# A change to a kernel

A Trainium2 kernel in raw Bass. Each change is traced through the code before it is run; then its result is given, and at the end why.

## The inputs

From the reference program:

~~~python
D_MODEL = 1024
BATCH = 1
SEQ = 256
DEPTH = 1
DEC_BATCH = 8
DEC_SEQ = 4
PAST_LEN = 1024
PAGE_SIZE = 128
MLA_HEADS = 8
MLA_NOPE = 64
MLA_ROPE = 32
MLA_V = 64
Q_LORA = 384
KV_LORA = 256
MLA_SCALE = (MLA_NOPE + MLA_ROPE) ** -0.5
DSA_HEADS = 8
DSA_KV_HEADS = 2
DSA_HEAD_DIM = 64
DSA_SCALE = DSA_HEAD_DIM ** -0.5
IDX_HEADS = 8
IDX_DIM = 64
IDX_ROPE = 32
IDX_TOPK_MAX = 256
IDX_W_SCALE = (IDX_HEADS * IDX_DIM) ** -0.5
REL_BUCKETS = 32
REL_MAX_DIST = 128
PEER_HEADS = 8
PEER_NKEYS = 128
PEER_EXPERTS = PEER_NKEYS * PEER_NKEYS
PEER_QDIM = 256
PEER_HALF = PEER_QDIM // 2
PEER_TOPK = 16
PEER_CHUNK = 256
ROPE_THETA = 10000.0
NORM_EPS = 1e-6
Q_BLOCK = 128
SPLITS = (Q_LORA, KV_LORA, MLA_ROPE, DSA_HEADS * DSA_HEAD_DIM, DSA_KV_HEADS * DSA_HEAD_DIM,
          DSA_KV_HEADS * DSA_HEAD_DIM, IDX_HEADS * IDX_DIM, IDX_DIM, IDX_HEADS)
D_IN = sum(SPLITS)
MIX_WIDTH = MLA_HEADS * MLA_V + DSA_HEADS * DSA_HEAD_DIM
kernel_name = 'hybrid_mla_dsa_peer_step'
~~~

The reference program's inputs, by name, type and shape:

~~~text
x_prompt: float32 [1, 256, 1024]
x_sample: float32 [8, 4, 1024]
cache_ckv: float32 [1, 80, 128, 256]
cache_krope: float32 [1, 80, 128, 32]
cache_k: float32 [1, 80, 128, 2, 64]
cache_v: float32 [1, 80, 128, 2, 64]
cache_kidx: float32 [1, 80, 128, 64]
page_table: int32 [8, 8]
rel_bias: float32 [32, 8]
g_attn: float32 [1, 1024]
w_in: float32 [1, 1024, 2024]
g_q: float32 [1, 384]
w_uq: float32 [1, 384, 768]
g_kv: float32 [1, 256]
w_uk: float32 [1, 256, 8, 64]
w_uv: float32 [1, 256, 8, 64]
w_out: float32 [1, 1024, 1024]
g_ffn: float32 [1, 1024]
w_pq: float32 [1, 1024, 2048]
peer_keys: float32 [1, 8, 2, 128, 128]
peer_u: float32 [1, 16384, 1024]
peer_v: float32 [1, 16384, 1024]
g_final: float32 [1024]
~~~

## The kernel

This version passes the check below. Parts that the changes do not touch are left out, as marked.

~~~python
import math
from contextlib import ExitStack
import numpy as np
import concourse.bass as bass
from concourse import mybir
F32 = mybir.dt.float32
U32 = mybir.dt.uint32
I32 = mybir.dt.int32
ALU = mybir.AluOpType
ACT = mybir.ActivationFunctionType
AX = mybir.AxisListType
DM, SEQ, NB, NT, PAST, PAGE = 1024, 256, 8, 4, 1024, 128
NPG = PAST // PAGE
NH, NOPE, ROPE, VD = 8, 64, 32, 64
# ... lines 15 to 25 left out
KEYS, EXPERTS, PTOP = 128, 128 * 128, 16
P = [128, 128, NB * NT]
# ... lines 28 to 33 left out
SK = PAST + NB * NT
UC = [(0, 512), (512, 512), (1024, NB * NT)]
NEG = -1e30
TAKEN = -3e38
GU = 1156
WD = 383
# ... lines 40 to 50 stand in the diff
SLOTS = [128, 128, 32]
BASE = [sum(SLOTS[:t]) for t in range(3)]
FRONT = 5 * W_IN + 4 * W_HEADS + 8 * W_PQ + sum(CHOOSE)
SHARES = [0, FRONT + 12 + 10 * W_PROMPT, FRONT + 2 * (NB + 1) + 2 * NB * sum(W_MID.values()) + 9 * W_IN]
def free(ap, *dims):
    return bass.AP(ap.tensor, ap.offset, [list(ap.ap[0])] + [list(d) for d in dims])
def build(nc, inp, cst, out, scr_d, scr_s):
    ctx = ExitStack()
    with ctx:
        def sb(name, shape, dt=F32):
            return ctx.enter_context(nc.sbuf_tensor(name, shape, dt))
        def sem(name):
# ... lines 63 to 69 stand in the diff
        g_ffn = sb("g_ffn_sb", [128, DM])
        g_fin = sb("g_fin_sb", [128, DM])
        g_q = sb("g_q_sb", [128, QL])
        g_kv = sb("g_kv_sb", [128, KVL])
        newmask = sb("newmask", [32, NB, 32])
        newmask_i = sb("newmask_i", [32, 32])
# ... lines 76 to 82 stand in the diff
        keys_t = sb("keys_t", [128, 16, KEYS])
# ... lines 84 to 91 stand in the diff
        v_nat = sb("v_nat", [128, 3, 128])
# ... lines 93 to 104 stand in the diff
        wflat = sb("wring", [128, NW * 8 * CW])
        wring = [wflat[:, i * 8 * CW:(i + 1) * 8 * CW].rearrange("p (k c) -> p k c", c=CW) for i in range(NW)]
        zflat = sb("z", [128, 2048])
        z = zflat[:, 0:DIN]
# ... lines 109 to 121 stand in the diff
        def carve(base, at, parts, *shape):
            n = int(np.prod(shape))
            a = base[0:parts, at:at + n]
            if len(shape) == 1:
                return a
            names = "abc"[:len(shape)]
            return a.rearrange(f"p ({' '.join(names)}) -> p {' '.join(names)}", **dict(zip(names[1:], shape[1:])))
        def region(name, parts, *shape):
            used[0] += int(np.prod(shape))
# ... lines 131 to 137 stand in the diff
        q_rope = region("q_rope", 128, NH * ROPE)
        qb_pairs = relu[0]
        cqn = region("cqn", 128, QL)
        kk = region("kk", 128, QKD)
        rope_a = region("rope_a", 128, NH, 32)
        rope_b = region("rope_b", 128, NH, 32)
        qq = region("qq", 128, NH, QKD)
        p_t = [xt_f[:, i * 512:(i + 1) * 512] for i in range(2)]
# ... lines 146 to 148 left out
        nat_k = [f[:, 0:1024].rearrange("p (b c) -> p b c", c=128) for f in pages_f]
        nat_v = [f[:, 1024:2048].rearrange("p (b c) -> p b c", c=128) for f in pages_f]
        nat_r = [carve(mix_f, 256 * (i + 1), 128, NPG, ROPE) for i in range(3)]
# ... lines 152 to 162 stand in the diff
        qq_s = qq_t[:, 0:2, :].rearrange("p h n -> p (h n)").rearrange("p (b q) -> p b q", q=32)
        o_s = carve(xt_f, 0, 128, 2, NH, 32)
        qblk = carve(xt_f, 512, 128, NB, 32)
        used[0] = 0
        sc = region("sc", 128, 4, KEYS)
        sv = region("sv", 128, 16, PTOP)
        si = region("si", 128, 16, PTOP)
        si_u = region("si_u", 128, 16, PTOP).bitcast(U32)
        cv = region("cv", 128, NH, PTOP)
        ci = region("ci", 128, NH, PTOP).bitcast(U32)
        ca = region("ca", 128, NH, PTOP).bitcast(U32)
        ea = region("ea", 128, NH * PTOP)
        eb = region("eb", 128, NH * PTOP)
        eu = region("eu", 128, NH * PTOP).bitcast(U32)
        gt = region("gt", 128, NH, PTOP)
        cands = [f.rearrange("p (h c) -> p h c", h=NH) for f in (v_ring_f[:, 0:2048], zflat[:, :], zflat[:, :])]
        hot = ql_f[:, :].rearrange("p (s c) -> p s c", c=16)
        rows_f = rows[:, :, :].rearrange("p a b -> p (a b)")
        setup_at = [0]
        def setup_buf(name, parts, *shape):
            setup_at[0] += int(np.prod(shape))
            return carve(rows_f, setup_at[0] - int(np.prod(shape)), parts, *shape)
# ... lines 185 to 192 left out
        acc = ctx.enter_context(nc.psum_tensor("acc", [128, DM], F32))
        banks = [ctx.enter_context(nc.psum_tensor(f"bank{i}", [128, 512], F32)) for i in range(NRING)]
        bank_full = [sem(f"bank{i}_full") for i in range(NRING)]
        bank_free = [sem(f"bank{i}_free") for i in range(NRING)]
# ... lines 197 to 213 left out
        class Signal:
            def __init__(self, name, steps, unit=1):
                self.sem, self.unit, self.sent = sem(name), unit, 0
                self.at = {k: i + 1 for i, k in enumerate(steps)}
            def send(self, ins, step):
                self.sent += 1
                assert self.at[step] == self.sent, (self.at, step)
                ins.then_inc(self.sem, self.unit)
            def wait(self, eng, step):
                eng.wait_ge(self.sem, self.at[step] * self.unit)
        tiles = [0, 1, 2]
        first_in = sem("first_consts_in")
        consts_in = sem("consts_in")
        setup_in = sem("setup_in")
        small_w_in = sem("small_w_in")
        x_in = [sem(f"x{t}_in") for t in tiles]
        y_out = sem("y_stored")
        w_in_slot = [sem(f"w_slot{i}_in") for i in range(NW)]
        CHUNKS = [(t, w, c) for t in tiles for w, n in (("in", 8), ("out", 4), ("pq", 8)) for c in range(n)]
        W_DMAS = {"in": 1, "out": 3, "pq": 1}
        page_ids_in = sem("page_ids_in")
        idx_in = [sem(f"index_pages{b}_in") for b in range(NB)]
        lat_in = [sem(f"latent_pages{i}_in") for i in range(3)]
        kv_in = [sem(f"kv_pages{i}_in") for i in range(3)]
        lat_used = Signal("latent_pages_used", range(NB))
        kv_used = Signal("kv_pages_used", range(NB))
        scr_d_out, scr_s_out, bias_in = sem("scratch_d_out"), sem("scratch_s_out"), sem("bias_in")
        stored_z = sem("stored_z")
        met = sem("met")
# ... lines 243 to 246 left out
        HG = [NH * P[1] * (t + 1) // 512 for t in (0, 1)]
# ... lines 248 to 255 left out
        xn2_ready = Signal("xn2_ready", tiles)
# ... lines 257 to 262 left out
        slots_ready = Signal("slots_ready", tiles)
        chain_v, chain_a = sem("vector_chain"), sem("scalar_chain")
        links = {"v": 0, "a": 0}
        meetings = {}
        def link(eng, ins):
            k, s = {id(nc.vector): ("v", chain_v), id(nc.scalar): ("a", chain_a)}[id(eng)]
            links[k] += 1
            ins.then_inc(s, 1)
            eng.wait_ge(s, links[k])
        def chunk_count(n):
            return 16 * sum(W_DMAS[CHUNKS[m][1]] for m in range(n % NW, n + 1, NW))
        def meet(eng):
            meetings[id(eng)] = meetings.get(id(eng), 0) + 1
            eng.drain().then_inc(met, 1)
# ... lines 277 to 284 stand in the diff
            return 0 if t == 1 else W_IN
        handovers = {}
        class Experts:
            def __init__(self, name, slot, lag):
                self.slot, self.lag, self.done, self.n = slot, lag, 0, 0
                self.log = handovers[name] = []
            def front(self, t):
                self.t, self.weight = t, 0
            def share(self, w):
                if self.t == 0:
                    return
                self.weight += w
                self.log.append((self.t, w))
                assert self.weight <= SHARES[self.t], (self.t, self.weight)
                until = BASE[self.t - 1] + SLOTS[self.t - 1] * self.weight // SHARES[self.t] - self.lag
                while self.n < until:
                    self.slot(self.t - 1, self.n)
                    self.n += 1
            def rest(self, t):
                while self.n < BASE[t] + SLOTS[t]:
                    self.slot(t, self.n)
                    self.n += 1
        block = ctx.enter_context(nc.Block())
        T = nc.tensor
        V = nc.vector
        A = nc.scalar
        def mm(o, l, r, start=True, stop=True):
            return T.matmul(o, lhsT=l, rhs=r, start=start, stop=stop, skip_group_check=True)
        def tr(o, i):
            return T.transpose(o, i, ident[0:i.shape[0], 0:i.shape[0]])
        @block.tensor
        def _(pe):
            pe.wait_ge(first_in, FIRST_IN)
            def set_up():
# ... lines 319 to 330 left out
                relb_ready.wait(pe, 0)
                for h in range(NH):
                    b = take(pe, ("bias_d", h))
                    full(mm(b[:, 0:WD], relb_x[:, h, :], hot_u[:, GU - 384:GU - 384 + WD]), ("bias_d", h))
                for c in range(3):
                    w = min(512, WS - 512 * c)
                    b = take(pe, ("bias_s", c))
# ... lines 338 to 361 stand in the diff
                    full(i, (what, t, c))
            def chunk_wait(key):
                n = CHUNKS.index(key)
                pe.wait_ge(w_in_slot[n % NW], chunk_count(n))
                return wring[n % NW]
            def heads_part(t):
                n, r0 = P[t], ROW0[t]
                post_ready.wait(pe, t)
# ... lines 370 to 384 left out
                for c in range(2):
                    b = take(pe, ("q", t, c))
                    for k in range(3):
                        i = mm(b[0:n, 0:384], cq_t[:, k, 0:n], w_uq[:, k, c * 384:(c + 1) * 384], k == 0, k == 2)
                    full(i, ("q", t, c))
                share(W_HEADS)
                qrope_ready.wait(pe, t)
# ... lines 392 to 402 left out
                for u in range(4):
                    b = take(pe, ("ql", t, u))
                    q, j = u // 2, u % 2
                    for m in range(2):
                        for c in range(2):
                            i = mm(b[:, (2 * c + m) * n:(2 * c + m + 1) * n],
                                   uk_t[j * 64:j * 64 + 64, 2 * q + m, c * 128:(c + 1) * 128],
                                   qn_t[j * 64:j * 64 + 64, 2 * q + m, 0:n])
                    full(i, ("ql", t, u))
                share(W_HEADS)
            def values_up(t):
                n = P[t]
                b = take(pe, ("uv", t))
                for h in range(NH):
                    for c in range(2):
                        i = mm(b[(h % 2) * 64:(h % 2) * 64 + 64, (h // 2) * n:(h // 2 + 1) * n],
                               w_uv[:, c, h * VD:(h + 1) * VD], (o_t if t < 2 else o_s)[:, c, h, 0:n], c == 0, c == 1)
                full(i, ("uv", t))
            def prompt(t):
# ... lines 422 to 425 left out
                for g in range(HG[t]):
                    b = take(pe, ("idx", t, g))
                    for j in range(hp):
                        i = mm(b[:, j * nk:(j + 1) * nk], qq_t[0:IDX, g * hp + j, :], kk_t[0:IDX, 0:nk])
# ... lines 430 to 447 left out
                def probs(kind, g):
                    probs_ready.wait(pe, (kind, t, g))
# ... lines 450 to 471 left out
                sel_ready.wait(pe, t)
# ... lines 473 to 489 left out
            def sample():
                r0 = ROW0[2]
                new = slice(r0, r0 + 32)
                def transposed(kind, b):
                    if kind == "m":
                        pe.wait_ge(lat_in[b % 3], 32 * (b // 3 + 1) * NPG)
# ... lines 496 to 507 left out
                    else:
                        if kind == "i":
                            pe.wait_ge(idx_in[b], 16 * NPG)
                        else:
                            pe.wait_ge(kv_in[b % 3], 32 * (b // 3 + 1) * NPG)
# ... lines 513 to 537 left out
                def turn(kind, b):
                    probs_ready.wait(pe, (kind, b))
# ... lines 540 to 554 left out
                wexp_ready.wait(pe, 0)
# ... lines 556 to 577 left out
                for kind in "md":
                    if kind == "d":
                        sel_ready.wait(pe, 2)
# ... lines 581 to 606 left out
            for t in tiles:
                n = P[t]
                experts.front(t)
                meet(pe)
                xn_ready.wait(pe, t)
# ... lines 612 to 630 left out
                xn2_ready.wait(pe, t)
# ... lines 632 to 634 left out
                for c in range(4):
                    b = take(pe, ("pq", c, t))
                    for half in range(2):
                        w = chunk_wait((t, "pq", 2 * c + half))
                        for j in range(2):
                            q = 2 * half + j
                            for k in range(8):
                                i = mm(b[:, q * n:(q + 1) * n], w[:, k, j * 128:(j + 1) * 128], xt[t][:, k, 0:n],
                                       k == 0, k == 7)
                        if half == 0:
                            w_even_used.send(i, (t, "pq", 2 * c))
# ... lines 646 to 650 left out
                    for j in range(4):
                        i = mm(b[0:n, j * 128:(j + 1) * 128], qp_t[c % 2][:, j, 0:n], keys_t[:, 4 * c + j, :])
# ... lines 653 to 655 left out
                if t:
                    experts.rest(t - 1)
            experts.rest(2)
        @block.scalar
        def _(act):
            def copy(name, o, i, last=True):
                c = A.activation(o, i, ACT.Copy)
                if last:
                    drained(c, name)
            def set_up():
# ... lines 666 to 672 left out
                    b = ready(act, ("bias_d", h))
                    copy(("bias_d", h), gd[:, h, :], b[:, 0:WD])
                for c in range(3):
# ... lines 676 to 695 stand in the diff
                square_ready.wait(act, step)
                root_ready.send(A.activation(s, s, ACT.Sqrt), step)
            def split(a, m, n):
                return a.rearrange("p (a b) -> p a b", a=m)[:, :, 0:n]
            def x_evac(what, t):
                for c in range(2):
                    b = ready(act, (what, t, c))
                    copy((what, t, c), xt[t][:, 4 * c:4 * c + 4, :], split(b[:, 0:4 * P[t]], 4, P[t]))
            def heads_part(t):
                n, r0 = P[t], ROW0[t]
                b = ready(act, ("cq", t))
                copy(("cq", t), cq_t[:, :, 0:n], split(b[:, 0:3 * n], 3, n))
# ... lines 708 to 723 left out
                copy(("qn", t), qn_t[:, :, 0:n], split(b[:, 0:4 * n], 4, n))
                for c in range(2):
# ... lines 726 to 728 left out
                    else:
                        copy(("qq", t, c), free(qq_s[:, 0, 16 * c:16 * c + 1], (NT, 4), (32, NB), (1, NT)),
                             free(b[0:QKD, 0:1], (32, 4), (NT, NB), (1, NT)))
                share(W_HEADS)
                for u in range(4):
# ... lines 734 to 738 left out
                    else:
                        for c in range(2):
                            copy(("ql", t, u), free(ql_s[:, c, 0, NT * h:NT * h + 1], (2 * NT, 2), (32, NB), (1, NT)),
                                 free(b[:, 64 * c:64 * c + 1], (32, 2), (NT, NB), (1, NT)), c == 1)
                share(W_HEADS)
            def prompt(t):
# ... lines 745 to 747 left out
                for g in range(HG[t]):
                    b = ready(act, ("idx", t, g))
                    if g >= 2:
                        relu_used.wait(act, (t, g - 2))
                    drained(A.activation(relu[g % 2][:, :], b[:, :], ACT.Relu), ("idx", t, g))
# ... lines 753 to 756 left out
                def exps(kind, g):
                    logits_sb.wait(act, (kind, t, g))
                    for j in range(hp):
                        s = s_b[g % 2][:, j * nk:(j + 1) * nk]
                        i = A.activation(s, s, ACT.Exp, bias=small[:, 32 + 8 * (g % 2) + j:33 + 8 * (g % 2) + j],
                                         accum_out=small[:, 48 + 8 * (g % 2) + j:49 + 8 * (g % 2) + j])
# ... lines 763 to 793 left out
            def sample():
# ... lines 795 to 816 left out
                def exps(kind, b):
                    logits_sb.wait(act, (kind, b))
# ... lines 819 to 857 left out
            def gate_exps(t):
                n = P[t]
                gate_sub.wait(act, t)
                gate_exp.send(A.activation(gt[0:n, :, :], gt[0:n, :, :], ACT.Exp), t)
            for t in tiles:
                n = P[t]
                experts.front(t)
# ... lines 865 to 904 left out
                if t:
                    experts.rest(t - 1)
                    root(("y", t - 1))
            experts.rest(2)
# ... lines 909 to 921 stand in the diff
                n = src.shape[0]
                a = small[0:n, col:col + 1]
                link(V, V.tensor_tensor_reduce(out=junk, in0=src, in1=src, scale=1.0, scalar=0.0, op0=ALU.mult,
                                               op1=ALU.add, accum_out=a))
                return V.tensor_scalar(a, a, 1.0 / width, EPS, ALU.mult, ALU.add)
            def norm(src, gain, o, col):
                a = small[0:src.shape[0], col:col + 1]
                return V.scalar_tensor_tensor(out=o, in0=src, scalar=a, in1=gain, op0=ALU.mult, op1=ALU.mult)
            def rms(src, gain, o, step, sig, t):
                square_ready.send(mean_square(src, DM, 4, o), step)
                root_ready.wait(dve, step)
                a = small[0:src.shape[0], 4:5]
                link(V, V.reciprocal(a, a))
                sig.send(norm(src, gain, o, 4), t)
                sig.wait(dve, t)
            def rope(t, src, heads, stride, o, o_stride):
                n = P[t]
                cc = free(ropet[0:n, t, 0:1], (0, heads), (1, 32))
                for half in range(2):
                    other = src.offset + 16 * (1 - half)
                    V.tensor_tensor(rope_b[0:n, 0:heads, 16 * half:16 * half + 16],
                                    bass.AP(src.tensor, other, [list(src.ap[0]), [stride, heads], [1, 16]]),
                                    free(ropet[0:n, t, 32 + 16 * half:33 + 16 * half], (0, heads), (1, 16)), ALU.mult)
                link(V, V.tensor_tensor(rope_a[0:n, 0:heads, :], free(src, (stride, heads), (1, 32)), cc, ALU.mult))
                return V.tensor_tensor(free(o, (o_stride, heads), (1, 32)), rope_a[0:n, 0:heads, :],
                                       rope_b[0:n, 0:heads, :], ALU.add)
            def post(t):
                n, zt = P[t], z
                if t == 0:
                    dve.wait_ge(setup_in, SETUP_IN)
                    V.tensor_copy(relb_x[:, :, :], free(relb[:, 0:1], (1, NH), (0, 128)))
                    relb_ready.send(V.tensor_copy(relb_s[:, :, :], free(relb[:, 0:1], (1, NH), (0, NT))), 0)
                    dve.wait_ge(consts_in, CONSTS_IN)
                read_done(dve, ("z", 3, t))
                link(V, V.tensor_copy(v_nat[0:n, t, :], zt[0:n, O_VB:O_VB + 128]))
                z_q, z_kv = zt[0:n, O_CQ:O_CQ + QL], zt[0:n, O_CKV:O_CKV + KVL]
                mean_square(z_q, QL, 0, cqn[0:n, :])
                square_ready.send(mean_square(z_kv, KVL, 1, ckv_nat[0:n, t, :]), ("z", t))
                root_ready.wait(dve, ("z", t))
                link(V, V.reciprocal(small[0:n, 0:2], small[0:n, 0:2]))
                norm(z_q, g_q[0:n, :], cqn[0:n, :], 0)
                norm(z_kv, g_kv[0:n, :], ckv_nat[0:n, t, :], 1)
                link(V, rope(t, zt[0:n, O_KR:O_KR + 1], 1, 32, kk[0:n, IDX:IDX + 1], 32))
                link(V, rope(t, zt[0:n, O_KI:O_KI + 1], 1, 32, kk[0:n, 0:1], 32))
                V.tensor_copy(kk[0:n, 32:IDX], zt[0:n, O_KI + 32:O_KI + IDX])
                V.tensor_scalar(small[0:n, 16:24], zt[0:n, O_WI:O_WI + NH], IDX_W, None, ALU.mult)
                for r in range(HR):
                    V.tensor_copy(free(qb_pairs[0:n, r * 128:r * 128 + 1], (64, 2), (1, 64)),
                                  free(zt[0:n, O_QB + r * HD:O_QB + r * HD + 1], (HR * HD, 2), (1, HD)))
                link(V, rope(t, zt[0:n, O_QI:O_QI + 1], NH, IDX, qq[0:n, 0, 0:1], QKD))
                post_ready.send(V.tensor_copy(qq[0:n, :, 32:IDX],
                                              free(zt[0:n, O_QI + 32:O_QI + 33], (IDX, NH), (1, 32))), t)
                post_ready.wait(dve, t)
                share(W_HEADS)
                read_done(dve, ("q", t, 1))
                qrope_ready.send(rope(t, q_rope[0:n, 0:1], NH, ROPE, qq[0:n, 0, IDX:IDX + 1], QKD), t)
                for i in range(3):
                    share(W_HEADS)
            def normalise(key, s, width, heads, n, c):
                exps_ready.wait(dve, key)
                rec = small[0:n, 64 + c:64 + c + heads]
                link(V, V.reciprocal(rec, small[0:n, 48 + c:48 + c + heads]))
                if heads == 1:
                    i = V.tensor_scalar(s, s, rec, None, ALU.mult)
                else:
                    v = s.rearrange("p (a b) -> p a b", a=heads)
                    i = V.tensor_tensor(v, v, free(rec, (1, heads), (0, width)), ALU.mult)
                probs_ready.send(i, key)
            def prompt(t):
# ... lines 991 to 994 left out
                for g in range(HG[t]):
                    read_done(dve, ("idx", t, g))
                    for j in range(hp):
# ... lines 998 to 1003 left out
                        else:
                            relu_used.send(i, (t, g))
                            relu_used.wait(dve, (t, g))
                    share(1)
                src = iscore[:, 0:nk]
                for r in range(TOPK_P // 8):
# ... lines 1010 to 1012 left out
                    src = iwork[:, 0:nk]
# ... lines 1014 to 1045 left out
            def sample():
# ... lines 1047 to 1094 left out
                def rounds():
                    for r in range(TOPK_S // 8 // NB):
                        link(V, V.max(small[0:32, 24:32], i_s))
                        link(V, V.match_replace(out=i_s, in_to_replace=small[0:32, 24:32], in_values=i_s, imm_value=TAKEN))
                for kind in "md":
# ... lines 1100 to 1108 left out
                    if kind == "m":
                        link(V, V.tensor_scalar(i_s, i_s, TAKEN, -NEG, ALU.is_equal, ALU.mult))
                        sel_ready.send(V.tensor_scalar(i_s, i_s, NEG, None, ALU.add), 2)
            def top16(score, work, values, index, last=None, pause=lambda: None):
# ... lines 1113 to 1115 left out
                link(V, i)
# ... lines 1117 to 1123 left out
                else:
                    link(V, i)
# ... lines 1126 to 1128 left out
                link(V, i)
# ... lines 1130 to 1132 left out
                link(V, i)
                pause()
            def choose(t):
                n, cand = P[t], cands[t]
# ... lines 1137 to 1140 left out
                link(V, V.tensor_tensor(cand[0:n, :, :].rearrange("p h (a b) -> p h a b", a=16),
                                        free(sv[0:n, 0, 0:1], (32, NH), (1, 16), (0, 16)),
                                        free(sv[0:n, 1, 0:1], (32, NH), (0, 16), (1, 16)), ALU.add))
# ... lines 1144 to 1147 left out
                gate_sub.send(V.tensor_tensor(gt[0:n, :, :], cv[0:n, :, :], free(cv[0:n, 0, 0:1], (PTOP, NH), (0, PTOP)),
                                              ALU.subtract), t)
                V.tensor_copy(si[0:n, :, :], si_u[0:n, :, :])
                for half, (op, imm, e) in enumerate(((ALU.logical_shift_right, 4, ea), (ALU.bitwise_and, 15, eb))):
                    link(V, V.tensor_scalar(ca[0:n, :, :], ci[0:n, :, :], imm, None, op))
                    link(V, V.tensor_tensor(hot[0:n, :, :], free(ca[0:n, 0, 0:1], (1, NH * PTOP), (0, 16)),
                                            free(iota16[0:n, 0:1], (0, NH * PTOP), (1, 16)), ALU.is_equal))
                    pause()
                    hv = free(hot[0:n, 0, 0:1], (256, NH), (16, PTOP), (1, 16))
# ... lines 1157 to 1189 stand in the diff
                meet(dve)
                dve.wait_ge(x_in[t], 16)
                if t == 0:
                    dve.wait_ge(first_in, FIRST_IN)
                rms(x[t][0:n, :], g_attn[0:n, :], z[0:n, 0:DM], ("x", t), xn_ready, t)
                if t == 1:
                    choose(0)
                share(w_in_weight(t))
                for c in range(4):
                    share(w_in_weight(t))
                    share(w_in_weight(t))
                meet(dve)
                post(t)
                if t < 2:
                    prompt(t)
                else:
                    meet(dve)
                    sample()
                meet(dve)
                for c in range(2):
                    share(W_IN)
                    b = ready(dve, ("wo", c, t))
                    h = x[t][0:n, c * 512:(c + 1) * 512]
                    drained(V.tensor_tensor(h, h, b[0:n, :], ALU.add), ("wo", c, t))
                    share(W_IN)
                for c in range(2):
# ... lines 1216 to 1222 stand in the diff
                    share(W_PQ)
                    b = ready(dve, ("sc", c, t))
                    top16([b[0:n, j * 128:(j + 1) * 128] for j in range(4)], [sc[0:n, j, :] for j in range(4)],
                          [sv[0:n, 4 * c + j, :] for j in range(4)], [si_u[0:n, 4 * c + j, :] for j in range(4)],
                          ("sc", c, t))
# ... lines 1228 to 1233 stand in the diff
            assert handovers["PE"] == handovers["Activation"] == handovers["DVE"]
            for t in (1, 2):
                assert sum(w for u, w in handovers["DVE"] if u == t) == SHARES[t], (t, sum(w for u, w in handovers["DVE"] if u == t))
        @block.gpsimd
        def _(pool):
# ... lines 1239 to 1246 left out
            for h in range(NH):
                nc.gpsimd.dma_start(bias_s[h * NT:(h + 1) * NT, 0:PAST + NT],
                                    bass.AP(scr_s.tensor, h * NT * WS + NT - 1, [[WS - 1, NT], [1, PAST + NT]])
                                    ).then_inc(bias_in, 16)
            for t in tiles:
                slots_ready.wait(pool, t)
                for j in range(SLOTS[t]):
                    n = BASE[t] + j
                    if n >= RU:
                        pool.wait_ge(dots_done, n - RU + 1)
                    nc.gpsimd.indirect_dma_start(
# ... lines 1258 to 1264 stand in the diff
        @block.sync
        def _(sp):
            def load(o, i, s):
                sp.dma_start(o, i).then_inc(s, 16)
            def bcast(src, n):
                return bass.AP(src.tensor, src.offset, [[0, 128], [1, n]])
# ... lines 1271 to 1277 stand in the diff
                     (g_kv[:, :], bcast(inp["g_kv"], KVL)), (newmask[:, :, :], cst["newmask"]),
                     (newmask_i[:, :], cst["newmask_i"]), (rep[:, :, :], cst["rep"]), (rowsum[:, :, :], cst["rowsum"]),
                     (ones[:, :], cst["ones"]),
                     (w_uq[:, :, :], inp["w_uq"][0].rearrange("(k p) n -> p k n", p=128)),
                     (w_uv[:, :, :], inp["w_uv"][0].rearrange("(k p) h v -> p k (h v)", p=128))]
            early.append((g_fin[:, :], bcast(inp["g_final"], DM)))
            assert 16 * len(early) == CONSTS_IN
            setup = [(relb[:, :], inp["rel_bias"]), (hot_u[:, :], cst["hot"]),
# ... lines 1286 to 1302 left out
            def chunk_used(n):
                t, w, c = CHUNKS[n]
                if c % 2 == 0:
                    w_even_used.wait(sp, CHUNKS[n])
                else:
                    ready(sp, ({"in": "z", "out": "wo", "pq": "pq"}[w], c // 2, t))
            page_of = []
            def chunks(t, w, first, last, ids=0):
                for c in range(first, last):
# ... lines 1312 to 1315 left out
                    for i in range(len(page_of), len(page_of) + ids):
                        page_of.append(sp.value_load(page_sb[0:1, i:i + 1], min_val=0,
                                                     max_val=inp["cache_k"].shape[1] - 1))
            def store_rows(t):
                n, zt = P[t], z
                post_ready.wait(sp, t)
                for name, src in (("ckv", ckv_nat[0:n, t, :]), ("kr", kk[0:n, IDX:QKD]), ("k", zt[0:n, O_KB:O_KB + 128]),
                                  ("v", zt[0:n, O_VB:O_VB + 128]), ("ki", kk[0:n, 0:IDX])):
                    o = out[name + "_p"][t * 128:(t + 1) * 128, :] if t < 2 else out[name + "_s"]
                    sp.dma_start(o, src).then_inc(stored_z, 16)
            def pages(which, b):
# ... lines 1327 to 1330 left out
                def move(p, pg):
                    for o, table in moves:
# ... lines 1333 to 1335 left out
                        sp.dma_start(o[:, bass.ds(p, 1), :].rearrange("p a c -> p (a c)"),
                                     tb[bass.ds(pg, 1), :, :].rearrange("a p c -> p (a c)")).then_inc(arrived, 16)
                if b < PRELOADED:
                    for p in range(NPG):
                        move(p, page_of[b * NPG + p])
                else:
                    with sp.Fori(0, NPG) as p:
                        move(p, sp.value_load(page_sb[0:1, bass.ds(p + b * NPG, 1)], min_val=0,
                                              max_val=inp["cache_k"].shape[1] - 1))
# ... lines 1345 to 1351 stand in the diff
            for o, i in early:
                load(o, i, consts_in)
            load(page_sb[:, :], inp["page_table"].rearrange("(o b) p -> o (b p)", o=1), page_ids_in)
            load(x[1][:, :], inp["x_prompt"][0, 128:256, :], x_in[1])
            chunks(0, "in", 2, 8)
            for t in (0, 1):
# ... lines 1358 to 1360 left out
                if t == 1:
                    sp.wait_ge(page_ids_in, 16)
                chunks(t, "pq", 0, 8, t * PRELOADED)
                chunks(t + 1, "in", 0, 2)
                if t == 1:
                    output(0)
                    load(x[2][0:P[2], :], inp["x_sample"].rearrange("b t d -> (b t) d"), x_in[2])
                chunks(t + 1, "in", 2, 8)
            store_rows(2)
            ready(sp, ("z", 3, 2))
            for b in range(2):
                pages("index", b)
            sp.wait_ge(stored_z, 240)
            ready(sp, ("kv", 2))
            pages("lat", 0)
            for b in range(2, NB):
                pages("index", b)
            for b in range(1, NB):
                if b < 3:
                    ready(sp, ("pi", NB // 2 * b - 1, 1))
                else:
                    lat_used.wait(sp, b - 3)
                pages("lat", b)
            for b in range(NB):
                if b < 3:
                    lat_used.wait(sp, max(a for a in range(NB) if a % 3 == b))
                else:
                    kv_used.wait(sp, b - 3)
                pages("kv", b)
            for c in (1, 0):
                kv_used.wait(sp, max(a for a in range(NB) if a % 3 == c + 1))
# ... lines 1392 to 1396 left out
            sp.wait_ge(y_out, 48)
            sp.wait_ge(stored_z, 240)
def shape_constants():
    f = np.float32
    pos = np.concatenate([np.arange(SEQ), np.tile(PAST + np.arange(NT), NB)]).astype(f)
    inv = (f(10000.0) ** (-np.arange(16, dtype=f) / f(16))).astype(f)
    ang = pos[:, None] * inv
    cos, sin = np.cos(ang).astype(f), np.sin(ang).astype(f)
    dist = np.maximum(PAST + NT - 1 - np.arange(GU), 0)
    nf = np.maximum(dist, 1).astype(f)
    large = 16 + (np.log(nf / f(16)) / f(math.log(8.0)) * f(16)).astype(np.int32)
    bucket = np.where(dist < 16, dist, np.minimum(large, REL_B - 1))
    col = np.arange(256)[None, :] - 128
    r = np.arange(32)
    b, t = r // NT, r % NT
    ht = np.arange(32) % NT
    s = np.arange(NB)
# ... lines 1414 to 1420 stand in the diff
        "sel": sel, "iota": np.tile(np.arange(16), (128, 1)),
        "rope": np.concatenate([cos, cos, -sin, sin], 1),
        "newmask": newmask, "newmask_i": newmask_i, "rep": rep, "rowsum": rep.transpose(2, 1, 0),
        "ones": np.ones((32, 1)), "hot": np.arange(REL_B)[:, None] == bucket[None, :],
    }
    return {k: np.ascontiguousarray(v, dtype=f) for k, v in c.items()}
INPUTS = ["x_prompt", "x_sample", "cache_ckv", "cache_krope", "cache_k", "cache_v", "cache_kidx", "page_table",
          "rel_bias", "g_attn", "w_in", "g_q", "w_uq", "g_kv", "w_uk", "w_uv", "w_out", "g_ffn", "w_pq", "peer_keys",
          "peer_u", "peer_v", "g_final"]
OUTPUTS = {"y_p": (SEQ, DM), "y_s": (32, DM), "ckv_p": (SEQ, KVL), "kr_p": (SEQ, ROPE), "k_p": (SEQ, 128),
           "v_p": (SEQ, 128), "ki_p": (SEQ, IDX), "ckv_s": (32, KVL), "kr_s": (32, ROPE), "k_s": (32, 128),
           "v_s": (32, 128), "ki_s": (32, IDX)}
SHAPES = [(1, SEQ, DM), (NB, NT, DM), (1, 1, SEQ, KVL), (1, 1, SEQ, ROPE), (1, 1, SEQ, KG, HD), (1, 1, SEQ, KG, HD),
          (1, 1, SEQ, IDX), (1, NB, NT, KVL), (1, NB, NT, ROPE), (1, NB, NT, KG, HD), (1, NB, NT, KG, HD),
          (1, NB, NT, IDX)]
def kernel(**inputs):
# ... lines 1437 to 1439 left out
    arrays, inp, cst, out = {}, {}, {}, {}
    for name in INPUTS:
        a = np.ascontiguousarray(inputs[name])
        arrays[f"in_{name}"] = a
        inp[name] = nc.dram_tensor(f"in_{name}", a.shape, mybir.dt.from_np(a.dtype), kind="ExternalInput").ap()
    inp["peer_u"], inp["peer_v"] = (inp[n].rearrange("l e d -> (l e) d") for n in ("peer_u", "peer_v"))
    for name, a in shape_constants().items():
        arrays[f"const_{name}"] = a
        cst[name] = nc.dram_tensor(f"const_{name}", a.shape, F32, kind="ExternalInput").ap()
# ... lines 1449 to 1452 left out
    build(nc, inp, cst, out, scr_d, scr_s)
    r = run(nc, [arrays], core_ids=[0])
    return tuple(r.results[0][f"out_{n}"].reshape(s) for n, s in zip(OUTPUTS, SHAPES))
~~~

## The check

Each version is built for the chip and then run in the instruction-level simulator with its race detector on. The run must end, and the outputs must be finite and agree with the reference within bounds. A version can fail by a data race, a semaphore race, a deadlock, NaN or inf, wrong values, a read of memory that it has not written, or a refusal by the build. The simulator fills memory that was never written with NaN and refuses most reads of bytes that still belong to an earlier tile.

## Change 1, to the kernel above

~~~diff
--- before.py
+++ after.py
@@ -40,11 +40,12 @@
 WS = 1031
 FIRST_IN, CONSTS_IN, SETUP_IN = 16 * 2, 16 * 16, 16 * 4
 NRING = 6
-SHARED = 5760
+SHARED = 4456
 NW = 2
 CW = 256
-RU, RV, RD = 5, 7, 3
-RC = 8
+RU, RV, RD = 4, 8, 2
+QUAD = 4
+RC = 2 * QUAD
 W_IN, W_PQ, W_HEADS, W_PROMPT, W_MID = 1, 2, 4, 5, {"m": 4, "d": 2}
 CHOOSE = [3] * 9
 PRELOADED = 4
@@ -63,7 +64,7 @@
             return ctx.enter_context(nc.semaphore(name))
         ident = sb("ident", [128, 128])
         tri = sb("tri", [128, 256])
-        sel_sample = sb("sel_sample", [128, 128])
+        sel32 = sb("sel32", [128, 32])
         iota16 = sb("iota16", [128, 16])
         ropet = sb("ropet", [128, 3, 64])
         g_attn = sb("g_attn_sb", [128, DM])
@@ -76,7 +77,6 @@
         rep = sb("rep", [32, NB, 32])
         rowsum = sb("rowsum", [32, NB, 32])
         ones = sb("ones", [32, 1])
-        page_sb = sb("page_sb", [1, NB * NPG], I32)
         w_uq = sb("w_uq_sb", [128, 3, NH * QKD])
         uk_t = sb("uk_t", [128, HR, KVL])
         w_uv = sb("w_uv_sb", [128, 2, NH * VD])
@@ -84,8 +84,8 @@
         bias_d = sb("bias_d", [128, NH, 256])
         bias_s = sb("bias_s", [32, SK])
         x_b = [sb(f"x{i}", [128, DM]) for i in range(2)]
-        xn2_b = [sb(f"xn2_{i}", [128, DM]) for i in range(2)]
-        x, xn2 = [x_b[t % 2] for t in range(3)], [xn2_b[t % 2] for t in range(3)]
+        x = [x_b[t % 2] for t in range(3)]
+        xr = sb("xr", [128, QUAD, DM])
         eid = [sb(f"eid{t}", [128, SLOTS[t]], U32) for t in range(3)]
         gate = [sb(f"gate{t}", [128, SLOTS[t]]) for t in range(3)]
         ckv_nat = sb("ckv_nat", [128, 3, KVL])
@@ -93,12 +93,13 @@
         ckv_t = sb("ckv_t", [128, 2, 288])
         kk_t = sb("kk_t", [QKD, 288])
         kb_t = sb("kb_t", [128, 288])
-        small = sb("small", [128, 256])
+        small = sb("small", [128, 128 + NB * NPG])
+        page_sb = small[0:1, 128:128 + NB * NPG].bitcast(I32)
         rows = sb("rows", [128, RU + RV, DM])
         u_ring = [rows[:, i, :] for i in range(RU)]
         v_ring_f = rows[:, RU:RU + 2, :].rearrange("p a b -> p (a b)")
         v_ring = [rows[:, RU + i, :] for i in range(RV)]
-        d_ring = [sb(f"diag{i}", [128, 128]) for i in range(RD)]
+        spread = [sb(f"spread{i}", [128, QUAD, 32]) for i in range(RD)]
         dots = sb("dots", [128, RC])
         gelus = sb("gelus", [128, RC])
         wts = sb("wts", [128, RC])
@@ -109,13 +110,14 @@
         xt_f = sb("xt", [128, 1024])
         xt = [xt_f[:, 0:8 * P[t]].rearrange("p (k n) -> p k n", k=8) for t in range(3)]
         mix_f = sb("mix_t", [128, 1024])
+        xn2 = mix_f
         mix_t = [mix_f[:, 0:8 * P[t]].rearrange("p (k n) -> p k n", k=8) for t in range(3)]
         ql_f = sb("ql_t", [128, 2048])
         ql_t = ql_f[:, :].rearrange("p (c h n) -> p c h n", c=2, h=NH)
         qq_t = sb("qq_t", [QKD, NH, 128])
         qn_t = sb("qn_t", [128, HR, 128])
         qb_t = sb("qb_t", [128, HR, 128])
-        cq_t = sb("cq_t", [128, 3, 128])
+        cq_t = qn_t[:, 0:3, :]
         qp_t = [qb_t, qn_t]
         shared = sb("shared", [128, SHARED])
         used = [0]
@@ -131,7 +133,7 @@
             assert used[0] <= SHARED, (name, used)
             return carve(shared, used[0] - int(np.prod(shape)), parts, *shape)
         s_b = [region(f"s{i}", 128, 512) for i in range(2)]
-        relu = [region(f"relu{i}", 128, 512) for i in range(2)]
+        relu = s_b
         iscore = region("iscore", 128, 256)
         iwork = region("iwork", 128, 256)
         q_nope = region("q_nope", 128, NH * NOPE)
@@ -152,11 +154,11 @@
         nat_i = [carve(wflat, 512 * i, 128, NPG, IDX) for i in range(NB)]
         used[0] = 0
         ckp_t = region("ckp_t", 128, 2, PAST)
-        kr_t = region("kr_t", 128, PAST)
+        kr_t = carve(ql_f, 512, 128, PAST)
         ki_t = [ckp_t[0:IDX, i, :] for i in range(2)]
         s_s = [region(f"s_s{i}", 32, SK) for i in range(2)]
         pt_s = region("pt_s", 128, 9, 32)
-        wexp = region("wexp", 32, NB, 32)
+        wexp = carve(xt_f, 768, 32, NB, 32)
         wcol = region("wcol", 32, NB)
         ql_s = carve(ql_f, 0, 128, 2, NB, 32)
         i_s = carve(ql_f, 512, 32, SK)
@@ -277,8 +279,8 @@
             eng.wait_ge(met, 3 * meetings[id(eng)])
         u_in = [sem(f"u{i}_in") for i in range(RU)]
         v_in = [sem(f"v{i}_in") for i in range(RV)]
-        dots_done, gelu_done, wts_done = sem("dots_done"), sem("gelu_done"), sem("weights_done")
-        diag_done, sums_done = sem("diagonals_done"), sem("sums_done")
+        dots_done, gelu_done = sem("dots_done"), sem("gelus_of_quads_done")
+        spread_done, sums_done = sem("spread_weights_of_quads_done"), sem("sums_of_quads_done")
         acc_read = Signal("acc_read", tiles)
         y_ready = Signal("y_ready", tiles)
         def w_in_weight(t):
@@ -338,24 +340,30 @@
                     full(mm(b[0:32, 0:w], relb_s[:, :, :].rearrange("p h t -> p (h t)"), hot_u[:, c * 512:c * 512 + w]),
                          ("bias_s", c))
             def sum_slot(t, n):
-                m = P[t]
-                if n == BASE[t]:
+                if n % QUAD < QUAD - 1:
+                    return
+                m, u = P[t], n // QUAD
+                if u == BASE[t] // QUAD:
                     if t:
                         acc_read.wait(pe, t - 1)
                     for c in range(2):
                         mm(acc[0:m, c * 512:(c + 1) * 512], ident[0:m, 0:m], x[t][0:m, c * 512:(c + 1) * 512], True, False)
-                pe.wait_ge(diag_done, n + 1)
-                pe.wait_ge(v_in[n % RV], (n // RV + 1) * 16)
+                pe.wait_ge(spread_done, u + 1)
+                for j in range(QUAD):
+                    v = u * QUAD + j
+                    pe.wait_ge(v_in[v % RV], (v // RV + 1) * 16)
                 for c in range(2):
-                    i = mm(acc[0:m, c * 512:c * 512 + 512], d_ring[n % RD][:, 0:m],
-                           v_ring[n % RV][:, c * 512:c * 512 + 512], False, False)
+                    for j in range(QUAD):
+                        g = 32 * j if t < 2 else 0
+                        i = mm(acc[g:g + 32, c * 512:c * 512 + 512], spread[u % RD][:, j, :],
+                               v_ring[(u * QUAD + j) % RV][:, c * 512:c * 512 + 512], False, False)
                 i.then_inc(sums_done, 1)
             experts = Experts("PE", sum_slot, 2)
             share = experts.share
             def transpose_x(t, what):
                 for c in range(2):
                     b = take(pe, (what, t, c))
-                    src = z if what == "x" else xn2[t]
+                    src = z if what == "x" else xn2
                     for j in range(4):
                         k = 4 * c + j
                         i = tr(b[:, j * P[t]:(j + 1) * P[t]], src[0:P[t], k * 128:(k + 1) * 128])
@@ -676,20 +684,14 @@
                     w = min(512, WS - 512 * c)
                     b = ready(act, ("bias_s", c))
                     copy(("bias_s", c), gs[:, c * 512:c * 512 + w], b[0:32, 0:w])
-            def weigh_slot(t, n):
-                k = n % RC
+            def gelu_slot(t, n):
+                if n % QUAD < QUAD - 1:
+                    return
+                u = n // QUAD
+                k = u * QUAD % RC
                 act.wait_ge(dots_done, n + 1)
-                A.activation(gelus[:, k:k + 1], dots[:, k:k + 1], ACT.Gelu).then_inc(gelu_done, 1)
-                act.wait_ge(gelu_done, n + 1)
-                j = n - BASE[t]
-                A.activation(wts[:, k:k + 1], gelus[:, k:k + 1], ACT.Copy, scale=gate[t][:, j:j + 1]).then_inc(wts_done, 1)
-                act.wait_ge(wts_done, n + 1)
-                if n >= RD:
-                    act.wait_ge(sums_done, n - RD + 1)
-                m = P[t]
-                A.activation(d_ring[n % RD][:, 0:m], (ident if t < 2 else sel_sample)[:, 0:m], ACT.Copy,
-                             scale=wts[:, k:k + 1]).then_inc(diag_done, 1)
-            experts = Experts("Activation", weigh_slot, 1)
+                A.activation(gelus[:, k:k + QUAD], dots[:, k:k + QUAD], ACT.Gelu).then_inc(gelu_done, 1)
+            experts = Experts("Activation", gelu_slot, 1)
             share = experts.share
             def root(step, cols=slice(4, 5)):
                 s = small[0:P[step[1]], cols]
@@ -909,13 +911,29 @@
             root(("y", 2))
         @block.vector
         def _(dve):
+            def spread_weights(t, u):
+                k, j = u * QUAD % RC, u * QUAD - BASE[t]
+                w = wts[:, k:k + QUAD]
+                dve.wait_ge(gelu_done, u + 1)
+                link(V, V.tensor_tensor(w, gelus[:, k:k + QUAD], gate[t][:, j:j + QUAD], ALU.mult))
+                if u >= RD:
+                    dve.wait_ge(sums_done, u - RD + 1)
+                V.tensor_tensor(spread[u % RD][:, :, :], free(sel32[:, 0:1], (0, QUAD), (1, 32)),
+                                free(w, (1, QUAD), (0, 32)), ALU.mult).then_inc(spread_done, 1)
             def dot_slot(t, n):
-                k = n % RC
+                k, j = n % RC, n % QUAD if t < 2 else 0
                 dve.wait_ge(u_in[n % RU], (n // RU + 1) * 16)
-                if n >= RC:
-                    dve.wait_ge(gelu_done, n - RC + 1)
-                V.tensor_tensor_reduce(out=u_ring[n % RU], in0=u_ring[n % RU], in1=xn2[t][:, :], scale=1.0, scalar=0.0,
+                V.tensor_tensor_reduce(out=u_ring[n % RU], in0=u_ring[n % RU], in1=xr[:, j, :], scale=1.0, scalar=0.0,
                                        op0=ALU.mult, op1=ALU.add, accum_out=dots[:, k:k + 1]).then_inc(dots_done, 1)
+                if n == BASE[t] + SLOTS[t] - 1:
+                    spread_weights(t, n // QUAD)
+                elif n % QUAD == 0 and n > BASE[t]:
+                    spread_weights(t, n // QUAD - 1)
+            def replicate(t):
+                for j in range(QUAD if t < 2 else 1):
+                    for q in range(4):
+                        i = V.tensor_copy(xr[32 * q:32 * q + 32, j, :], xn2[32 * j:32 * j + 32, :])
+                link(V, i)
             experts = Experts("DVE", dot_slot, 0)
             share = experts.share
             def mean_square(src, width, col, junk):
@@ -1157,33 +1175,35 @@
                     link(V, V.tensor_tensor(hv, hv, free(si[0:n, half, 0:1], (32, NH), (0, PTOP), (1, 16)), ALU.mult))
                     link(V, V.tensor_reduce(out=e[0:n, :], in_=hot[0:n, :, :], axis=AX.X, op=ALU.add))
                     pause()
-                o = eid[t] if t < 2 else eu
-                link(V, V.scalar_tensor_tensor(out=o[0:n, :], in0=ea[0:n, :], scalar=float(KEYS), in1=eb[0:n, :],
+                link(V, V.scalar_tensor_tensor(out=eu[0:n, :], in0=ea[0:n, :], scalar=float(KEYS), in1=eb[0:n, :],
                                                op0=ALU.mult, op1=ALU.add))
+                for j in range(QUAD if t < 2 else 1):
+                    for q in range(4):
+                        i = V.tensor_copy(grouped(eid[t], t, j, q), eu[32 * j:32 * j + 32, q::4])
+                slots_ready.send(i, t)
                 pause()
                 gate_exp.wait(dve, t)
                 link(V, V.tensor_reduce(out=small[0:n, 96:104], in_=gt[0:n, :, :], axis=AX.X, op=ALU.add))
                 link(V, V.reciprocal(small[0:n, 104:112], small[0:n, 96:104]))
                 rc = free(small[0:n, 104:105], (1, NH), (0, PTOP))
-                if t < 2:
-                    slots_ready.send(V.tensor_tensor(gate[t][0:n, :].rearrange("p (h k) -> p h k", h=NH), gt[0:n, :, :],
-                                                     rc, ALU.mult), t)
-                else:
-                    link(V, V.tensor_tensor(gt[0:n, :, :], gt[0:n, :, :], rc, ALU.mult))
-                    gf = gt[0:n, :, :].rearrange("p h k -> p (h k)")
+                link(V, V.tensor_tensor(gt[0:n, :, :], gt[0:n, :, :], rc, ALU.mult))
+                gf = gt[0:n, :, :].rearrange("p h k -> p (h k)")
+                for j in range(QUAD if t < 2 else 1):
                     for q in range(4):
-                        V.tensor_copy(gate[2][q * 32:q * 32 + 32, :], gf[:, q * 32:q * 32 + 32])
-                        if q:
-                            V.tensor_copy(xn2[2][q * 32:q * 32 + 32, :], xn2[2][0:32, :])
-                        i = V.tensor_copy(eid[2][q * 32:q * 32 + 32, :], eu[0:32, q * 32:q * 32 + 32])
-                    slots_ready.send(i, t)
-                slots_ready.wait(dve, t)
+                        i = V.tensor_copy(grouped(gate[t], t, j, q), gf[32 * j:32 * j + 32, q::4])
+                link(V, i)
+            def grouped(a, t, j, q):
+                return a[32 * q:32 * q + 32, j::4] if t < 2 else a[32 * q:32 * q + 32, :]
             def finish(t):
                 n = P[t]
                 dve.wait_ge(sums_done, BASE[t] + SLOTS[t])
                 acc_read.send(V.tensor_copy(x[t][0:n, :], acc[0:n, :]), t)
                 acc_read.wait(dve, t)
-                rms(x[t][0:n, :], g_fin[0:n, :], xn2[t][0:n, :], ("y", t), y_ready, t)
+                if t == 1:
+                    dve.wait_ge(y_out, 16)
+                if t == 2:
+                    dve.wait_ge(y_out, 32)
+                rms(x[t][0:n, :], g_fin[0:n, :], xn2[0:n, :], ("y", t), y_ready, t)
             for t in tiles:
                 n = P[t]
                 experts.front(t)
@@ -1216,7 +1236,7 @@
                     read_done(dve, ("wo", c, t))
                 if t == 2:
                     dve.wait_ge(y_out, 16)
-                rms(x[t][0:n, :], g_ffn[0:n, :], xn2[t][0:n, :], ("h", t), xn2_ready, t)
+                rms(x[t][0:n, :], g_ffn[0:n, :], xn2[0:n, :], ("h", t), xn2_ready, t)
                 share(W_IN)
                 for c in range(4):
                     share(W_PQ)
@@ -1228,6 +1248,8 @@
                 if t:
                     choose(t)
                     experts.rest(t - 1)
+                replicate(t)
+                if t:
                     finish(t - 1)
             experts.rest(2)
             finish(2)
@@ -1258,7 +1280,7 @@
                         out=u_ring[n % RU], out_offset=None, in_=inp["peer_u"],
                         in_offset=bass.IndirectOffsetOnAxis(ap=eid[t][:, j:j + 1], axis=0)).then_inc(u_in[n % RU], 16)
                     if n >= RV:
-                        pool.wait_ge(sums_done, n - RV + 1)
+                        pool.wait_ge(sums_done, (n - RV) // QUAD + 1)
                     nc.gpsimd.indirect_dma_start(
                         out=v_ring[n % RV], out_offset=None, in_=inp["peer_v"],
                         in_offset=bass.IndirectOffsetOnAxis(ap=eid[t][:, j:j + 1], axis=0)).then_inc(v_in[n % RV], 16)
@@ -1271,7 +1293,7 @@
             sp.dma_start(x[0][:, :], inp["x_prompt"][0, 0:128, :]).then_inc(x_in[0], 16)
             load(g_attn[:, :], bcast(inp["g_attn"], DM), first_in)
             load(ident[:, :], cst["ident"], first_in)
-            early = [(tri[:, :], cst["tri"]), (sel_sample[:, :], cst["sel"]), (iota16[:, :], cst["iota"]),
+            early = [(tri[:, :], cst["tri"]), (sel32[:, :], cst["sel"]), (iota16[:, :], cst["iota"]),
                      (ropet[:, 0:2, :], cst["rope"][0:256, :].rearrange("(a p) c -> p a c", p=128)),
                      (ropet[0:32, 2, :], cst["rope"][256:288, :]),
                      (g_ffn[:, :], bcast(inp["g_ffn"], DM)), (g_q[:, :], bcast(inp["g_q"], QL)),
@@ -1345,7 +1367,7 @@
             def output(t):
                 y_ready.wait(sp, t)
                 o = out["y_p"][t * 128:(t + 1) * 128, :] if t < 2 else out["y_s"]
-                sp.dma_start(o, xn2[t][0:P[t], :]).then_inc(y_out, 16)
+                sp.dma_start(o, xn2[0:P[t], :]).then_inc(y_out, 16)
             chunks(0, "in", 0, 2)
             for o, i in setup:
                 load(o, i, setup_in)
@@ -1414,7 +1436,7 @@
     rep = (b[:, None, None] == s[None, :, None]) & (t[:, None, None] == ht[None, None, :])
     newmask = np.where((b[None, None, :] == s[None, :, None]) & (t[None, None, :] <= ht[:, None, None]), 0, NEG)
     newmask_i = np.where((b[None, :] == b[:, None]) & (t[None, :] <= t[:, None]), 0, NEG)
-    sel = (np.arange(128)[:, None] % 32) == np.arange(128)[None, :]
+    sel = (np.arange(128)[:, None] % 32) == np.arange(32)[None, :]
     c = {
         "ident": np.eye(128),
         "tri": np.where(col <= np.arange(128)[:, None], 0, NEG),
~~~

### Trace

1. The diff, hunk by hunk.
 - Constants: SHARED 5760→4456, RU/RV/RD 5,7,3→4,8,2, QUAD=4, RC=8.
 - `sel_sample` [128,128] becomes `sel32` [128,32].
 - `page_sb` moves into `small` columns 128..191.
 - `xn2_b` goes; `xr` [128,4,1024] comes.
 - `d_ring` becomes `spread`.
 - `xn2 = mix_f`; `cq_t` becomes a view of `qn_t`; `relu = s_b`; `kr_t` and `wexp` move to `ql_f` and `xt_f`.
 - Semaphores: `wts_done` and `diag_done` go, `spread_done` comes, and `gelu_done` and `sums_done` are renamed as counts of quads.
 - PE `sum_slot` works once per quad, with four 32-column matmuls per half.
 - ACT `gelu_slot` works once per quad.
 - DVE gains `spread_weights` and `replicate`; `dot_slot` reads `xr`.
 - `choose` regroups `eid` and `gate` and sends `slots_ready` earlier.
 - `finish` gains `y_out` waits and writes the single `xn2`.
 - The main loop calls `replicate(t)` before `finish(t-1)`.
 - Pool's `sums_done` wait is divided by QUAD; SP's output source becomes the single `xn2`, and the constant `sel` shrinks.

2. Space. In `shared`, the sample set is 2048 (`ckp_t`) + 2112 (two of 1056) + 288 + 8 = 4456, exactly SHARED. The printed prompt set is 1024+256+256+512+256+384+96+256+256+768 = 4064. The choose set is 512+768+7*128 = 2176. The assert holds on printed lines. Per partition, additions are 16384 + 1024 bytes; removals are 8192 (xn2), 5216 (shared), 1536 (cq), 1536 (diag), 384 (sel), 256 (page) and 256 (small), or 17376. Growth is 32 bytes, and `rows` stays at 12 slots. The full total is not formed here.

3. Are the new matmuls legal? `spread[u % RD][:, j, :]` is K=128, M=32, and the output starts at partition 32j, giving 512 fp32 in one bank. The Trainium skill allows column tiles at 0/32/64/96. The seed `mm(acc[0:m, ...], ident, x, True, False)` sets the bits over every quadrant that it writes in each bank, and later matmuls have start False, so they add. For t=2, `g` is 0 and only partitions 0..31 are written. This closes.

4. Do the gathered slots map correctly? `eid[t]` column n=4a+j, partitions 32q.., holds `eu[32j:32j+32, q::4]`, index 4a+q. `gate` uses the same map, and `xr[32q.., j]` holds tokens 32j... `sel32` maps partition p to column p%32, so output partition 32j + p%32 is the right token. This closes as values.

5. Is the ring `dots` reused too early without the old `gelu_done` wait? Slot n=8 writes column 0. At n=4 DVE ran `spread_weights(t, 0)`, which waits `gelu_done` 1, so quad 0 was read. Slot 12 writes column 4 after n=8 waited for `gelu_done` 2. At the tile end, n=127 calls quad 31, and n=128 fails `n > BASE[t]`, so no quad is done twice. `gelu_slot` waits `dots_done` n+1 at n=3, 7, ..., 287. Counts agree.

6. Pool and rings. Gather n=8 into `v_ring[0]` waits `sums_done` (8-8)//4+1 = 1, after quad 0. n=12 waits 2; n=287 waits 279//4+1 = 70. `u_ring` slot n waits `dots_done` n-3. `spread_weights` for u=2 waits `sums_done` 1; u=71 waits 70. All of these use quad units, and the maxima lie below 72.

7. What does `sums_done` count now? `sum_slot` begins `if n % QUAD < QUAD - 1: return` and ends with a single `i.then_inc(sums_done, 1)` after both c loops. Tile 0, slots 0..127, gives 32 increments; tile 1 gives 32 more (64); tile 2 gives 8 (72). `sums_done` is a plain `sem(...)`, not a `Signal`, so no unit scales it.

8. Which other waits use it? `finish` keeps `dve.wait_ge(sums_done, BASE[t] + SLOTS[t])`, a line the diff leaves as context. For t=0 it asks 0+128 = 128, for t=1 256, for t=2 288. Could the count ever reach 128? Step 7 gives 72 as the total of the whole run. No other printed line increments `sums_done`.

9. How far does the run go first? `finish(0)` is reached by DVE at the end of iteration t=1, after `experts.rest(0)` and `replicate(1)`. At that point PE can bring `sums_done` to 32. PE's quad 32 (n=131) begins with `acc_read.wait(pe, 0)`, and `acc_read` step 0 is sent only by `finish(0)` after its wait. So PE stops at 32, DVE waits for 128, and ACT waits for `root(("y", 0))`, whose `square_ready` comes from DVE. SP's `output(0)` waits on `y_ready`. The cycle is closed on every schedule.

10. Remaining places up to that point. `relu = s_b`: relu is read by DVE before the later logits of the same tile; the intervening lines are left out. `cq_t` on `qn_t`: ACT's `qn` copy follows the transposes of `q_nope`, which need the q banks, filled by matmuls that read `cq_t`; ordered. `xn2` on `mix_f`: the norm follows `read_done(dve, ("wo", c, t))`, after the output projection has read it. Rewriting `mix_f` in t=1 follows `meet` calls that come after `replicate(0)`.

11. Reuse of `mix_f` in t=2 by `nat_r` loads or the mix copies against the `y` store would matter only after `finish(0)`, which is never passed. `gate` is written after `slots_ready` is sent, but Pool reads only `eid`, and DVE reads `gate` after `link(V, i)`.

12. Weighing. The printed aliases show no earlier failure, though some lines are left out. The certain fault is the slot-count wait of `finish` against a semaphore that now counts quads: 128 asked, 32 available, 72 at most. The forecast is that the engines stop at the end of the second tile and the run does not end.

Verdict before the run: it deadlocks (chance of passing: 2 in 100).

### Result

The version deadlocked.

~~~text
DeadlockException: Deadlock detected!
simulate(): machine quiescent with 12 timeline(s) still parked — deadlock:
  Core 0: DVE waits for PE, PE waits for ACT, ACT waits for DVE.
  The program has branches, so an instruction said to be still to come may never run.
  Core 0: DVE is stuck at I-5745 (TensorCopy, kernel.py:1200): sums_of_quads_done (Sem178) is 32 and must be >= 128. PE I-1695 (Matmult, kernel.py:314) would add 1, but comes 88 instructions after I-1593, where PE is stuck; 39 more instructions would add to it.
  Core 0: PE is stuck at I-1593 (EventSemaphore, just before kernel.py:316): met (Sem143) is 19 and must be >= 21. ACT I-4040 (Drain, just before kernel.py:699) would add 1, but comes 1 instruction after I-4039, where ACT is stuck; 10 more instructions would add to it.
  Core 0: ACT is stuck at I-4039 (Activation, kernel.py:699): mean_square_rea
~~~

## Trying a fix

Steps 7 to 9 found it: DVE is stuck in `finish(0)` with `sums_of_quads_done` at 32, asked for 128. PE is instead parked at `met`, 19 of 21, behind ACT, which waits on DVE. The bound must be in quads: 32, 64, 72.

~~~diff
--- before.py
+++ after.py
@@ -1197,5 +1197,5 @@
             def finish(t):
                 n = P[t]
-                dve.wait_ge(sums_done, BASE[t] + SLOTS[t])
+                dve.wait_ge(sums_done, (BASE[t] + SLOTS[t]) // QUAD)
                 acc_read.send(V.tensor_copy(x[t][0:n, :], acc[0:n, :]), t)
                 acc_read.wait(dve, t)
~~~

All tile ends are multiples of `QUAD`, so the bounds 32, 64 and 72 are exactly the finished quads; `finish(0)` can pass and the cycle opens. No space is added. The third tile now runs for the first time: the `y` store out of `mix_f` against the later latent page loads, and `kr_t` beside `i_s` in `ql_f`, partly rest on left-out lines. They are the main risk, but a pass is likelier. Chance of passing: 73 in 100.

The patched version passed the check.

The run confirms that `finish` had waited in the wrong unit. The patch cures the fault, gives up no part of the change and adds no order beyond what `finish` needs. It was not run on a chip. The passing run flags none of the risks in the forecast, which rested partly on left-out lines. `kr_t` and `i_s` both start at column 512 of `ql_f`, but the kernel uses `kr_t` only at partitions 64 to 95 (`IDX:QKD`) and `i_s` only at partitions 0 to 31, so their accesses share no bytes. No printed `y_out` wait stands before `pages("lat", 0)`; one there would order the `y` store before the `mix_f` loads directly.

## Why change 1 failed

The rule comes from the code: a `wait_ge` passes only when its semaphore reaches that number, so the bound must be in the producer's unit. Before the change the line was right, because PE added one per slot. A chip would hang as well: the code never supplies the old bound, and the Trainium skill on debugging hangs lists unsatisfiable semaphore waits as a cause.

The trace in hindsight. The forecast before the run was right, and steps 7 and 8 decided it.

Step 6 ends with a false sentence. Its `dots_done` wait for `u_ring` counts slots, not quads, and reaches 284 at slot 287; only its `sums_done` waits are in quads and stay below 72. The slot unit is correct there, because DVE adds one to `dots_done` per slot.

Step 9 is right that PE's quad 32 "begins with `acc_read.wait(pe, 0)`", but false where it concludes "So PE stops at 32" for that reason. PE stood earlier, at the first `meet` of tile 2, and waited for ACT. The value 32 and the deadlock stand.

Step 10's reading of `relu = s_b` rested partly on left-out lines. Step 11 named the reuse of `mix_f` against the `y` store without calling it a fault. The failing version never got past `finish(0)`; the patched version did, and the check reported no race there. The printed waits order that store before the latent loads only indirectly: SP waits for `stored_z` at 240, and the stores that this counts include the five of tile 2, issued after `output(0)`.

To carry over. When a change makes one increment stand for a group of slots, list every wait on that semaphore, unchanged context lines included, and check that each threshold is the count that the producer has reached when the slots that the wait needs are done. A threshold above the producer's total, or above what it can give before it needs the waiter, never passes; one that is too low can pass too early.
